# A change to a kernel

A Trainium2 kernel in Tile. Each change is traced through the code before it is run; then its result is given, and at the end why.

## The inputs

From the reference program:

~~~python
D_MODEL = 1024
BATCH = 1
SEQ = 512
DEPTH = 1
N_HEADS = 8
HEAD_DIM = 64
N_KV_HEADS = 2
IDX_HEADS = 8
IDX_DIM = 64
TOPK_MAX = 256
Q_BLOCK = 64
N_BUCKETS = 32
MAX_DISTANCE = 128
D_RNN = D_MODEL
N_RNN_BLOCKS = 8
RNN_BLOCK = D_RNN // N_RNN_BLOCKS
RNN_CONV = 4
LRU_C = 8.0
D_FF = 2816
FFN_CONV = 3
EPS = 1e-6
ATTN_WIDTH = N_HEADS * HEAD_DIM
KV_WIDTH = N_KV_HEADS * HEAD_DIM
SPLITS = (ATTN_WIDTH, KV_WIDTH, KV_WIDTH, IDX_HEADS * IDX_DIM, IDX_DIM, IDX_HEADS, D_RNN, D_RNN, D_MODEL, D_MODEL)
N_IN = 5448
kernel_name = "hybrid_dsa_rglru_convffn_block"
_drawn_inputs = setup_inputs
def setup_inputs(seed: int = 0) -> dict:
    key = jax.random.key(seed)
    ks = jax.random.split(key, 32)
    f32 = jnp.float32
    def nrm(k, shape, scale):
        return jax.random.normal(k, shape, f32) * scale
    L = DEPTH
    a0 = jax.random.uniform(ks[13], (L, D_RNN), f32, 0.9, 0.999)
    p = a0 ** (1.0 / LRU_C)
    lam = jnp.log(p) - jnp.log1p(-p)
    return {
        "x": nrm(ks[0], (BATCH, SEQ, D_MODEL), 1.0),
        "c": nrm(ks[1], (BATCH, D_MODEL), 1.0),
        "w_ada": nrm(ks[2], (L, D_MODEL, 6 * D_MODEL), D_MODEL ** -0.5),
        "b_ada": nrm(ks[3], (L, 6 * D_MODEL), 0.02),
        "g_mix": 1.0 + nrm(ks[4], (L, D_MODEL), 0.02),
        "w_in": nrm(ks[5], (L, D_MODEL, N_IN), D_MODEL ** -0.5),
        "b_in": nrm(ks[6], (L, N_IN), 0.01),
        "rel_bias": nrm(ks[7], (N_BUCKETS, N_HEADS), 0.5),
        "conv_rnn_w": nrm(ks[8], (L, RNN_CONV, D_RNN), RNN_CONV ** -0.5),
        "conv_rnn_b": nrm(ks[9], (L, D_RNN), 0.01),
        "w_rg": nrm(ks[10], (L, N_RNN_BLOCKS, RNN_BLOCK, RNN_BLOCK), RNN_BLOCK ** -0.5),
        "b_rg": nrm(ks[11], (L, D_RNN), 0.01),
        "w_ig": nrm(ks[12], (L, N_RNN_BLOCKS, RNN_BLOCK, RNN_BLOCK), RNN_BLOCK ** -0.5),
        "b_ig": nrm(ks[14], (L, D_RNN), 0.01),
        "lru_lambda": lam,
        "w_o_attn": nrm(ks[15], (L, ATTN_WIDTH, D_MODEL), ATTN_WIDTH ** -0.5),
        "w_o_rnn": nrm(ks[16], (L, D_RNN, D_MODEL), D_RNN ** -0.5),
        "w_out": nrm(ks[17], (L, D_MODEL, D_MODEL), D_MODEL ** -0.5),
        "g_ffn": 1.0 + nrm(ks[18], (L, D_MODEL), 0.02),
        "w_up": nrm(ks[19], (L, D_MODEL, 2 * D_FF), D_MODEL ** -0.5),
        "conv_ffn_w": nrm(ks[20], (L, FFN_CONV, 2 * D_FF), FFN_CONV ** -0.5),
        "conv_ffn_b": nrm(ks[21], (L, 2 * D_FF), 0.01),
        "w_down": nrm(ks[22], (L, D_FF, D_MODEL), D_FF ** -0.5),
        "g_final": 1.0 + nrm(ks[23], (D_MODEL,), 0.02),
    }
def setup_inputs(seed=0):
    import zlib
    import numpy as np
    out = dict(_drawn_inputs(seed))
    spreads = {}
    factors = {'g_mix': 3.336,
     'b_in': 4.363,
     'conv_rnn_b': 5.063,
     'b_rg': 41.531,
     'b_ig': 24.481,
     'g_ffn': 5.802,
     'conv_ffn_b': 25.825,
     'g_final': 8.503}
    for name, (base, spread) in spreads.items():
        noise = np.random.default_rng([zlib.crc32(name.encode()), seed]).standard_normal(out[name].shape)
        drawn = base * np.exp(spread * noise) if base else spread * noise
        out[name] = __import__('jax').numpy.asarray(drawn.astype(out[name].dtype))
    for name, factor in factors.items():
        out[name] = (out[name] * factor).astype(out[name].dtype)
    return out
~~~

## The kernel

This version passes the check below. Parts that the changes do not touch are left out, as marked.

~~~python
import math
from contextlib import ExitStack
import numpy as np
import concourse.bass as bass
import concourse.tile as tile
from concourse import mybir
from concourse._compat import with_exitstack
from concourse.masks import make_identity
F32 = mybir.dt.float32
F32R = mybir.dt.float32r
AF = mybir.ActivationFunctionType
ALU = mybir.AluOpType
D = 1024
S = 512
KT = D // 128
TT = S // 128
D_FF = 2816
FT = D_FF // 128
EPS = 1e-6
NSEL = 128
N_BUCKETS = 32
MAX_DISTANCE = 128
OFF_Q, OFF_K, OFF_V, OFF_QI, OFF_KI, OFF_XR, OFF_YR, OFF_GA, OFF_GB = (
    0, 512, 640, 768, 1280, 1352, 2376, 3400, 4424)
FILL = -3.0e38
TAKEN = -3.4e38
MASKED = -1.0e30
G0 = [("xr", j) for j in range(4)] + [("yr", j) for j in range(3)]
REST = [("yr", 3), ("qi", 0), ("xr", 4), ("qi", 1), ("yr", 4), ("qi", 2), ("xr", 5), ("qi", 3), ("yr", 5), ("kw", 0),
        ("xr", 6), ("k", 0), ("yr", 6), ("v", 0), ("xr", 7), ("q", 0), ("yr", 7), ("q", 1), ("q", 2), ("q", 3)]
REST += [("gb", j) for j in range(8)] + [("ga", j) for j in range(8)]
TILES = G0 + REST
SLOTS = {"W": 3, "w": 6, "t": 75, "b": 8}
SHAPES = {"W": [128, 2048], "w": [128, 1024], "t": [128, 512], "b": [128, 512]}
INFLATE = 1.6
HORIZON = 40.0
EARLY = 3
LAST = 5
ADA0 = 24
ISTEP = {1: 8.0, 2: 36.0, 3: 75.0}
IW = {1: 18.0, 2: 30.0, 3: 45.0}
ASTEP = {0: 62.0, 1: 80.0, 2: 105.0, 3: 145.0}
AW = [8.0, 10.0, 14.0, 17.0]
def tile_columns(kind, j):
    if kind == "q":
        return list(range(OFF_Q + 64 * j, OFF_Q + 64 * j + 64)) + \
            list(range(OFF_Q + 64 * (j + 4), OFF_Q + 64 * (j + 4) + 64))
    if kind == "kw":
        return list(range(OFF_KI, OFF_KI + 72)) + [-1] * 56
    base = {"k": OFF_K, "v": OFF_V, "qi": OFF_QI, "xr": OFF_XR, "yr": OFF_YR,
            "ga": OFF_GA, "gb": OFF_GB}[kind]
    return list(range(base + 128 * j, base + 128 * j + 128))
_COLS = {}
# ... lines 54 to 58 left out
NCOLS = _n
class Buf:
    def __init__(self, kind, shape, dtype, name, reserve=0):
        self.kind, self.shape, self.dtype, self.name, self.reserve = kind, tuple(shape), dtype, name, reserve
        self.real = None
        self.users = []
        self.first = None
        self.left = 0
        self.end = 0.0
    def __getitem__(self, idx):
        return View(self, self.box(idx), ())[idx]
    def box(self, idx=()):
        if not isinstance(idx, tuple):
            idx = (idx,)
        out = []
        for d, n in enumerate(self.shape):
            i = idx[d] if d < len(idx) else slice(None)
            out.append((i, i + 1) if isinstance(i, int) else i.indices(n)[:2])
        return out
    @property
    def all(self):
        return View(self, self.box(), ())
class View:
    def __init__(self, buf, box, ops):
        self.buf, self.bx, self.ops = buf, box, ops
    def _add(self, f):
        return View(self.buf, self.bx, self.ops + (f,))
    def __getitem__(self, idx):
        return self._add(lambda a: a[idx])
    def bitcast(self, dt):
        return self._add(lambda a: a.bitcast(dt))
    def rearrange(self, s, **kw):
        return self._add(lambda a: a.rearrange(s, **kw))
    def ap(self):
        a = self.buf.real
        for f in self.ops:
            a = f(a)
        return a
def vw(a):
    return a.all if isinstance(a, Buf) else a
def real(a):
    if isinstance(a, Buf):
        return a.real
    return a.ap() if isinstance(a, View) else a
def overlap(a, b):
    return all(x[0] < y[1] and y[0] < x[1] for x, y in zip(a, b))
SETS = {"Exp": (0,), "Tanh": (0, 2, 11, 18), "Sigmoid": (2,), "Sqrt": (3,), "Gelu_apprx_tanh": (11,), "Silu": (18,)}
# ... lines 106 to 108 left out
LAT = {"pe": {"pe": 0.0, "act": 0.2, "dve": 0.2, "pool": 0.2, "sp": 0.2},
# ... lines 110 to 113 left out
class Plan:
    def __init__(self):
        self.ops = []
        self.fix = None
        self.soft = None
        self.hor = HORIZON
        self.after = 0.0
    def op(self, engs, reads, writes, emit, func=None, hold=(), n=1, tag="", follow=None):
        o = Op()
        o.engs, o.emit, o.func = engs, emit, func
        o.n, o.tag = n, tag
        o.soft, o.hor, o.after = self.soft, self.hor, self.after
        o.idx, o.fixed, o.succ = len(self.ops), self.fix, []
        deps, bufs = {follow} - {None}, []
        o.weak = set()
        for is_w, vs in ((False, reads), (True, writes)):
            for v in vs:
                if v is None or not isinstance(v, (Buf, View)):
                    continue
                v = vw(v)
                b = v.buf
                for box, w, p in b.users:
                    if (w or is_w) and overlap(box, v.bx):
                        deps.add(p)
        for is_w, vs in ((False, reads), (True, writes)):
            for v in vs:
                if v is None or not isinstance(v, (Buf, View)):
                    continue
                v = vw(v)
                v.buf.users.append((v.bx, is_w, o))
                if v.buf not in bufs:
                    bufs.append(v.buf)
        bufs += hold
        deps.discard(o)
        for b in bufs:
            if b.first is None:
                b.first = o
            elif b.kind in SLOTS and b.first not in deps:
                o.weak.add(b.first)
        deps.discard(o)
        o.weak -= deps
        deps |= o.weak
        o.deps, o.bufs = deps, bufs
        for p in deps:
            p.succ.append(o)
        self.ops.append(o)
        return o
    def order(self):
# ... lines 162 to 197 left out
        def slot_time(o, now):
# ... lines 199 to 204 left out
            for k, (n, r) in need.items():
                q = fifo[k]
                if k in ("W", "w"):
                    if q[0] is not o:
                        return None
                elif r:
                    i = 0
                    while i < r and i < len(q) and q[i] is not o:
# ... lines 213 to 304 left out
def block_kernel(ctx: ExitStack, tc: tile.TileContext, x, cols, wada1, wada2, win0, win, wgate,
                 wo_rnn, wo_attn, w_out, w_up, w_down, rows, rel_bias, onehot, out):
    nc = tc.nc
    const = ctx.enter_context(tc.tile_pool(name="const", bufs=1))
    pools = {"W": ctx.enter_context(tc.tile_pool(name="big", bufs=SLOTS["W"])),
             "w": ctx.enter_context(tc.tile_pool(name="wpool", bufs=SLOTS["w"])),
             "t": ctx.enter_context(tc.tile_pool(name="tp", bufs=SLOTS["t"])),
             "s": ctx.enter_context(tc.tile_pool(name="sm", bufs=24)),
             "b": ctx.enter_context(tc.tile_pool(name="pp", bufs=SLOTS["b"], space=bass.MemoryType.PSUM)),
             "d": ctx.enter_context(tc.tile_pool(name="dr", bufs=1, space=bass.MemoryType.DRAM)),
             "c": const}
    P = Plan()
    uid = [0]
    def buf(kind, shape, dtype, name, reserve=0):
        uid[0] += 1
        return Buf(kind, shape, dtype, f"{name}_{uid[0]}", reserve)
    def t2(dt=F32, shape=(128, 512), name="t"):
        return buf("t", shape, dt, name, 10)
    def bank(reserve=0):
        return buf("b", (128, 512), F32, "ps", reserve)
    def small(shape=(128, 8), name="s"):
        return buf("s", shape, F32, name)
    def cst(shape, name):
        return buf("c", shape, F32, name)
    def alloc(b):
        if b.real is None:
            tag = {"c": b.name, "s": f"s{b.shape[1]}", "d": b.name}.get(b.kind, b.kind)
            b.real = pools[b.kind].tile(list(b.shape), b.dtype, name=b.name, tag=tag)
    def width(v):
        v = vw(v)
        n = 1
        for lo, hi in v.bx[1:]:
            n *= hi - lo
        return n
    def is_ps(v):
        return isinstance(v, (Buf, View)) and vw(v).buf.kind == "b"
    ENG = {"dve": nc.vector, "pool": nc.gpsimd, "act": nc.scalar}
    def dma(dst, src, nbytes, reads=()):
        P.op({"sp": max(0.5, nbytes / 360e3)}, list(reads), [dst],
             lambda e: nc.sync.dma_start(real(dst), src() if callable(src) else src))
    def act(dst, src, func, bias=0.0, scale=1.0, accum=None, hold=()):
        n = width(src)
        cost = 0.04 + 0.00094 * n + 0.093 * sum(isinstance(v, (Buf, View)) for v in (bias, scale, accum))
        kw = {}
        def emit(e):
            if isinstance(bias, (Buf, View)) or bias:
                kw["bias"] = real(bias)
            if isinstance(scale, (Buf, View)) or scale != 1.0:
                kw["scale"] = real(scale)
            if accum is not None:
                kw["accum_out"] = real(accum)
            nc.scalar.activation(real(dst), real(src), func, **kw)
        P.op({"act": cost}, [src, bias, scale], [dst, accum], emit, func=func.name, hold=hold, n=1 + (accum is not None), tag="act")
    def tt(dst, a, b, op, engs=("dve",)):
        n = max(width(a), width(b))
        c = {"dve": 0.07 + 0.00104 * n, "pool": 0.03 + 0.00234 * n}
        P.op({e: c[e] for e in engs}, [a, b], [dst],
             lambda e: ENG[e].tensor_tensor(real(dst), real(a), real(b), op=op), tag="tt")
    def stt(dst, a, s, b, op0, op1):
        n = width(dst)
        P.op({"dve": 0.07 + 0.00116 * n}, [a, s, b], [dst],
             lambda e: nc.vector.scalar_tensor_tensor(real(dst), real(a), real(s), real(b), op0=op0, op1=op1), tag="stt")
    def ts(dst, a, s1, s2, op0, op1=None, engs=("dve",)):
        n = width(dst)
        per = 0.00104 if is_ps(a) else 0.00053
        c = {"dve": 0.07 + per * n + 0.06 * sum(isinstance(v, (Buf, View)) for v in (s1, s2)),
             "pool": 0.05 + 0.0014 * n}
        kw = {} if op1 is None else {"op1": op1}
        P.op({e: c[e] for e in engs}, [a, s1, s2], [dst],
             lambda e: ENG[e].tensor_scalar(real(dst), real(a), real(s1), real(s2), op0=op0, **kw), tag="ts")
    def affine(dst, src, scale, shift):
        n = width(dst)
        def emit(e):
            if e == "act":
                nc.scalar.activation(real(dst), real(src), AF.Identity, bias=real(shift), scale=real(scale))
            else:
                nc.vector.tensor_scalar(real(dst), real(src), real(scale), real(shift), op0=ALU.mult, op1=ALU.add)
        P.op({"act": 0.226 + 0.00094 * n, "dve": 0.19 + 0.00104 * n}, [src, scale, shift], [dst], emit, tag="aff")
    def square(junk, v, accum, engs=("act", "dve")):
        n = width(v)
        c = {"act": 0.133 + 0.00094 * n, "dve": 0.07 + 0.00104 * n}
        def emit(e):
            if e == "act":
                nc.scalar.activation(real(junk), real(v), AF.Square, accum_out=real(accum))
            else:
                nc.vector.scalar_tensor_tensor(real(junk), real(v), 1.0, real(v), op0=ALU.mult, op1=ALU.mult,
                                               accum_out=real(accum))
        P.op({e: c[e] for e in engs}, [v], [junk, accum], emit, n={"act": 2, "dve": 1}, tag="sq")
    def scaled(dst, src, s):
        n = width(src)
        def emit(e):
            if e == "act":
                nc.scalar.activation(real(dst), real(src), AF.Copy, scale=real(s))
            else:
                nc.vector.tensor_scalar(real(dst), real(src), real(s), None, op0=ALU.mult)
        P.op({"act": 0.133 + 0.00094 * n, "dve": 0.13 + 0.00053 * n}, [src, s], [dst], emit, tag="sc")
    def vop(cost, reads, writes, fn, eng="dve", n=1):
        P.op({eng: cost}, reads, writes, lambda e: fn(), n=n, tag="vop")
    def mm(group):
        cost = 0.0
        reads, writes = [], []
        for ps, a, b, st, sp in group:
            n = width(b)
            fp = vw(b).buf.dtype == F32
            cost += max(0.107, 0.00042 * n) if not fp else max(0.214, 0.00168 * n)
            reads += [a, b]
            writes.append(ps)
        def emit(e):
            for ps, a, b, st, sp in group:
                nc.tensor.matmul(real(ps), real(a), real(b), start=st, stop=sp)
        P.op({"pe": cost}, reads, writes, emit, n=sum(1 + (vw(g[2]).buf.dtype == F32) for g in group), tag="mm")
    def mm3(ps, wh, wl, xh, xl, first, last):
        mm([(ps, wh, xh, first, False), (ps, wh, xl, False, False), (ps, wl, xh, False, last)])
    def mm_pair(two):
        group = []
        for k, (a, b) in enumerate(((1, 3), (1, 4), (2, 3))):
            group += [(t[0], t[a], t[b], k == 0, k == 2) for t in two]
        mm(group)
    def transposes(ps, srcs, follow=None):
        def emit(e):
            for i, s in enumerate(srcs):
                nc.tensor.transpose(real(ps[:, i * 128:(i + 1) * 128]), real(s), real(ident))
        return P.op({"pe": 0.109 * len(srcs)}, list(srcs) + [ident], [ps[:, :128 * len(srcs)]], emit, n=len(srcs),
                    tag="tr", follow=follow)
    def split(hi, lo, full, engs=("dve",)):
        act(hi, full, AF.Copy, hold=[vw(lo).buf])
        tt(lo, full, vw(hi).bitcast(F32), ALU.subtract, engs)
    clock = [16.0]
    def planned(us):
        P.fix = clock[0]
        clock[0] += us
    ct = cst((128, NCOLS), "ct")
    def col(name, j=0, n=1):
        o, w = _COLS[name]
        return ct[:, o + j:o + j + n]
    P.soft = -60.0
    dma(ct, cols, 128 * 4 * NCOLS)
    P.soft = None
    ident, ones, mhalf = cst((128, 128), "ident"), cst((128, 128), "ones"), cst((128, 1), "mhalf")
    def mk_ident():
        nc.gpsimd.memset(real(ident), 0.0)
        nc.gpsimd.affine_select(real(ident), real(ident), pattern=[[-1, 128]], compare_op=ALU.not_equal, fill=1.0,
                                base=0, channel_multiplier=1)
    vop(0.5, [], [ident], mk_ident, "pool", 2)
    vop(0.15, [], [ones], lambda: nc.vector.memset(real(ones), 1.0))
    vop(0.05, [], [mhalf], lambda: nc.vector.memset(real(mhalf), -0.5))
    xt = [[t2(name="x") for _ in range(2)] for _ in range(TT)]
    for t in range(TT):
        for h in range(2):
            P.soft = -59.0 + 2 * t + h
            dma(xt[t][h], x[t * 128:(t + 1) * 128, h * 512:(h + 1) * 512], 1 << 18)
    P.soft = 0.0
    csil, crow = cst((128, 8), "csil"), cst((128, 1024), "crow")
    act(csil, col("c", 0, 8), AF.Silu)
    for h in range(2):
        ps = bank()
        for k in range(4):
            dg = t2(shape=(128, 128), name="dg")
            ts(dg, ident, csil[:, 4 * h + k:4 * h + k + 1], None, ALU.mult, engs=("dve", "pool"))
            mm([(ps[:, k * 128:(k + 1) * 128], ones, dg, True, True)])
        act(crow[:, h * 512:(h + 1) * 512], ps, AF.Copy)
    P.soft = None
    def rstd_of(halves):
        parts = [small((128, 1), "ss") for _ in halves]
        ms = small((128, 1), "ms")
        for h, v in enumerate(halves):
            square(t2(name="junk")[:, :width(v)], v, parts[h])
            if h == 0:
                ts(ms, parts[0], 1.0 / D, EPS, ALU.mult, ALU.add)
            else:
                stt(ms, parts[h], 1.0 / D, ms, ALU.mult, ALU.add)
        r = small((128, 1), "rstd")
        vop(0.46, [ms, mhalf], [r],
            lambda: nc.gpsimd.tensor_tensor(real(r), real(ms), real(mhalf), op=ALU.pow), "pool")
        return r
    def normed(halves, after=0.0):
        r = rstd_of(halves)
        o = [t2(name="xs") for _ in range(2)]
        scaled(o[0], halves[0], r)
        P.after = after
        scaled(o[1], halves[1], r)
        P.after = 0.0
        return o
    def dots(dst, raw, e):
        r = raw[:, e, :]
        vop(1.3, [r, crow], [r, dst], lambda: nc.vector.scalar_tensor_tensor(
            real(r), real(r), 1.0, real(crow), op0=ALU.mult, op1=ALU.mult, accum_out=real(dst)))
    sc1p, modc = cst((128, 16), "sc1p"), cst((128, 32), "modc")
    ts(sc1p[:, 0:8], col("b_ada", 8, 8), 1.0, None, ALU.add)
    ts(sc1p[:, 8:16], col("b_ada", 32, 8), 1.0, None, ALU.add)
    def block_of(src, t, kt):
        return src[t][kt // 4][:, (kt % 4) * 128:(kt % 4) * 128 + 128]
    last_tr = [None]
    def modulate(src, kt, scale, shift):
        ps = bank(7)
        last_tr[0] = transposes(ps, [block_of(src, t, kt) for t in range(TT)], last_tr[0])
        full = t2(name="xf")
        act(full, ps, AF.Identity, scale=scale, bias=shift)
        hi, lo = t2(F32R, name="xh"), t2(F32R, name="xl")
        split(hi, lo, full)
        return hi, lo
    xs = [normed(xt[t], 14.0) for t in range(TT)]
    xn = []
    g0ps = [bank() for _ in G0]
    n0 = len(G0) * 128
    for kt in range(KT):
# ... lines 511 to 526 left out
        dots(sc, raw, 1)
        stt(modc[:, 8 + kt:9 + kt], sc, sc1p[:, kt:kt + 1], col("g_mix", kt), ALU.add, ALU.mult)
        dots(sh, raw, 0)
        tt(modc[:, kt:kt + 1], sh, col("b_ada", kt), ALU.add)
# ... lines 531 to 536 left out
        xn.append(modulate(xs, kt, modc[:, 8 + kt:9 + kt], modc[:, kt:kt + 1]))
        for n in range(len(G0)):
            c = slice(n % 4 * 128, n % 4 * 128 + 128)
            planned(0.65)
            mm3(g0ps[n], ws[n // 4][0][:, c], ws[n // 4][1][:, c], xn[kt][0], xn[kt][1], kt == 0, kt == KT - 1)
            P.fix = None
    P.after = 30.0
    sp8 = cst((128, 16), "sp8")
    lam = col("lam", 0, 8)
    u1, s1, s2, q1, mx = (cst((128, 8), n) for n in ("u1", "s1", "s2", "q1", "mx"))
    stt(u1, lam, -1.0, lam, ALU.mult, ALU.max)
    act(u1, u1, AF.Exp, scale=-1.0)
    ts(s1, u1, 2.0, None, ALU.add)
    vop(0.12, [s1], [s1], lambda: nc.vector.reciprocal(real(s1), real(s1)))
    tt(s1, s1, u1, ALU.mult)
    tt(s2, s1, s1, ALU.mult)
    ts(q1, s2, 1.0 / 19.0, None, ALU.mult)
    for n in (17, 15, 13, 11, 9, 7, 5, 3):
        stt(q1, q1, 1.0 / n, s2, ALU.add, ALU.mult)
    stt(q1, q1, 1.0, s1, ALU.add, ALU.mult)
    ts(mx, lam, -1.0, 0.0, ALU.mult, ALU.max)
    stt(mx, q1, 2.0, mx, ALU.mult, ALU.add)
    ts(sp8[:, 0:8], mx, 8.0, None, ALU.mult)
    ts(sp8[:, 8:16], mx, -8.0, None, ALU.mult)
    cbias, cedge, bw = cst((128, 8), "cbias"), cst((128, 24), "cedge"), cst((128, 32), "bw")
    for k in range(4):
        tt(bw[:, 8 * k:8 * k + 8], col("cw", 8 * k, 8), col("b_xr", 0, 8), ALU.mult)
    edge = [cedge.all.rearrange("p (j k) -> p k j", k=3)[:, k, :] for k in range(3)]
    ts(edge[2], bw[:, 0:8], 1.0, None, ALU.mult)
    tt(edge[1], bw[:, 0:8], bw[:, 8:16], ALU.add)
    tt(edge[0], edge[1], bw[:, 16:24], ALU.add)
    tt(cbias, edge[0], bw[:, 24:32], ALU.add)
    tt(cbias, cbias, col("cb", 0, 8), ALU.add)
    P.after = 0.0
    P.soft = 50.0
    graw = buf("W", (128, 8, 256), F32, "graw")
    dma(graw, wgate, 1 << 20)
    wg = []
    for a in range(4):
        hi, lo = t2(F32R, (128, 2, 256), "wgh"), t2(F32R, (128, 2, 256), "wgl")
        split(hi, lo, graw[:, 2 * a:2 * a + 2, :])
        wg.append((hi, lo))
    P.soft = None
    byname = {e: (e[0], e[1], win, n // 2, n % 2, KT) for n, e in enumerate(REST)}
    order = [byname[e] for e in REST if e[0] not in ("ga", "gb")]
    order += [byname["gb", j] for j in range(8)] + [byname["ga", j] for j in range(8)]
    order += [("wr", j, wo_rnn, j // 2, j % 2, KT) for j in range(8)]
    order += [("wa", j, wo_attn, j // 2, j % 2, 4) for j in range(8)]
    raws = {}
    def wtile(src, c, sub, nk):
        key = (id(src), c)
        if key not in raws:
            raws[key] = buf("W", (128, nk, 256), F32, "wr")
            dma(raws[key], src[c], 128 * nk * 256 * 4)
        hi, lo = buf("w", (128, nk, 128), F32R, "wh"), buf("w", (128, nk, 128), F32R, "wl")
        split(hi, lo, raws[key][:, :, sub * 128:(sub + 1) * 128])
        return hi, lo
    def proj(hi, lo, rhs, nk):
        ps = bank()
        for k in range(nk):
            planned(0.65)
            mm3(ps, hi[:, k, :], lo[:, k, :], rhs[k][0], rhs[k][1], k == 0, k == nk - 1)
            P.fix = None
        return ps
    bidx = {t: n for n, t in enumerate(TILES)}
    def bcol(kind, j):
        return col("b_in", bidx[kind, j])
    def evac_full(ps, kind, j):
        f = t2(name=kind)
        act(f, ps, AF.Identity, bias=bcol(kind, j))
        return f
    def evac_split(ps, kind, j):
        hi, lo = t2(F32R, name=kind + "h"), t2(F32R, name=kind + "l")
        act(hi, ps, AF.Identity, bias=bcol(kind, j))
        stt(lo, ps, bcol(kind, j), vw(hi).bitcast(F32), ALU.add, ALU.subtract)
        return hi, lo
    R = {}
    def rnn_x(j, ps):
        P.soft = clock[0] + 10.0
        xc = t2(name="xc")
        act(xc, ps, AF.Identity, scale=col("cw", 24 + j), bias=cbias[:, j:j + 1])
        for k in (2, 1, 0):
            s = 3 - k
            stt(xc[:, s:], ps[:, :S - s], col("cw", 8 * k + j), xc[:, s:], ALU.mult, ALU.add)
        tt(xc[:, 0:3], xc[:, 0:3], cedge[:, 3 * j:3 * j + 3], ALU.subtract)
        R[j] = xc
    yg = {}
    rnn = [None] * 8
    def take_y(j, ps):
        P.soft = clock[0] + 10.0
        yg[j] = evac_full(ps, "yr", j)
    def rnn_batch(js):
        base = clock[0] + 2.0
        def at(us):
            P.soft, P.hor = base + us, 1.0
        g = {}
        at(0.0)
        for j in js:
            xc = R[j]
            hi, lo = t2(F32R, name="xch"), t2(F32R, name="xcl")
            split(hi, lo, xc)
            whi, wlo = wg[j // 2]
            for e, b in ((0, "b_rg"), (1, "b_ig")):
                p = bank(2)
                c = slice(e * 128, (e + 1) * 128)
                mm3(p, whi[:, j % 2, c], wlo[:, j % 2, c], hi, lo, True, True)
                g[j, e] = t2(name="rg")
                act(g[j, e], p, AF.Sigmoid, bias=col(b, j))
            clock[0] += 1.3
        am = {}
        for j in js:
            at(5.0)
            r, u, xc = g[j, 0], g[j, 1], R[j]
            tt(u, u, xc, ALU.mult, ("dve", "pool"))
            t, a, m = t2(name="t"), t2(name="a"), t2(name="m")
            act(t, r, AF.Tanh, scale=sp8[:, j:j + 1])
            at(7.0)
            act(a, r, AF.Exp, scale=sp8[:, 8 + j:9 + j])
            tt(m, a, a, ALU.mult, ("dve", "pool"))
            stt(m, m, 1.0, t, ALU.add, ALU.mult)
            am[j] = (a, m)
        for j in js:
            a, m = am[j]
            u = g[j, 1]
            at(11.0)
            act(m, m, AF.Sqrt)
            tt(u, u, m, ALU.mult, ("dve", "pool"))
            h = t2(name="h")
            vop(0.61, [a, u], [h], lambda h=h, a=a, u=u: nc.vector.tensor_tensor_scan(
                real(h), real(a), real(u), 0.0, op0=ALU.mult, op1=ALU.add))
            y = yg[j]
            at(14.0)
            act(y, y, AF.Gelu_apprx_tanh)
            tt(y, y, h, ALU.mult, ("dve", "pool"))
            P.soft, P.hor = None, 20.0
            hi, lo = t2(F32R, name="rh"), t2(F32R, name="rl")
            split(hi, lo, y)
            rnn[j] = (hi, lo)
        P.soft, P.hor = None, HORIZON
    got = {}
    def idx_scores(i, wi):
        W = 128 * (i + 1)
        acc = t2(name="sc")
        kh, kl = got["kw", 0]
        c = slice(i * 128, (i + 1) * 128)
        for j in range(4):
            qh, ql = got["qi", j]
            pair = [(bank(2), slice(64 * e, 64 * e + 64)) for e in range(2)]
            mm_pair([(ps[:, :W], qh[r, c], ql[r, c], kh[r, :W], kl[r, :W]) for ps, r in pair])
            for e in range(2):
                h, ps = 2 * j + e, pair[e][0]
                rl = t2(name="rl")
                act(rl[:, :W], ps[:, :W], AF.Relu, scale=0.125)
                w = wi[:, 8 * i + h:8 * i + h + 1]
                if h == 0:
                    ts(acc[:, :W], rl[:, :W], w, None, ALU.mult)
                else:
                    stt(acc[:, :W], rl[:, :W], w, acc[:, :W], ALU.mult, ALU.add)
        d = acc[:, W - 128:W]
        vop(0.3, [d], [d], lambda: nc.gpsimd.affine_select(
            real(d), real(d), pattern=[[-1, 128]], compare_op=ALU.is_ge, fill=FILL, base=0, channel_multiplier=1), "pool")
        return acc
    def topk(i, acc):
        W = 128 * (i + 1)
        a = acc[:, :W]
        s0 = P.soft + 4.0
        for n in range(NSEL // 8):
            P.soft = s0 + IW[i] * n / 16
            m8 = small(name="m8")
            vop(0.07 + 0.00104 * W, [a], [m8], lambda m8=m8: nc.vector.max(real(m8), real(a)))
            vop(0.07 + 0.00104 * W, [a, m8], [a], lambda m8=m8: nc.vector.match_replace(real(a), real(m8), real(a), TAKEN))
        ts(a, a, -3.3e38, MASKED, ALU.is_gt, ALU.mult)
        return acc
    bt = []
    def bias_tables():
        rb = cst((128, 128), "rb")
        vop(0.15, [], [rb], lambda: nc.gpsimd.memset(real(rb), 0.0), "pool")
        dma(rb[:32, :8], rel_bias, 1024)
        scratch = buf("d", (8, 640), F32, "scratch")
        spread = buf("d", (128, 8 * 640), F32, "spread")
        for o, n in ((0, 512), (512, 128)):
            oh, g = t2(name="oh"), t2(name="g")
            dma(oh[:, :n], onehot[:, o:o + n], 128 * 4 * n)
            ps = bank()
            mm([(ps[:, :n], rb, oh[:, :n], True, True)])
            ts(g[:, :n], ps[:, :n], 8.0, None, ALU.mult)
            dma(scratch[:, o:o + n], lambda g=g, n=n: real(g[:8, :n]), 8 * 4 * n, [g[:8, :n]])
        dma(spread, lambda: real(scratch).rearrange("h u -> (h u)").unsqueeze(0).to_broadcast([128, 8 * 640]),
            128 * 640 * 32, [scratch])
        for h in range(0, 8, 2):
            b = t2(shape=(128, 2, 256), name="bt")
            def src(h=h):
                s0 = real(spread)[0:1, :]
                return bass.AP(tensor=s0.tensor, offset=s0.offset + 640 * h + 127 + 256,
                               ap=[[8 * 640 - 1, 128], [640, 2], [1, 256]])
            dma(b, src, 1 << 18, [spread])
            bt.extend([b[:, 0, :], b[:, 1, :]])
    def attn_probs(i, mask, g):
        W = 128 * (i + 1)
        out = []
        kh, kl = got["k", 0]
        c = slice(i * 128, (i + 1) * 128)
        s0 = P.soft
        for h in range(4 * g, 4 * g + 4):
            P.soft, P.hor = s0 + AW[i] * (h % 4) / 5.0, 5.0
            bm = t2(name="bm")
            near = min(W, 256)
            if W > near:
                ts(bm[:, :W - near], mask[:, :W - near], bt[h][:, 0:1], 1.0, ALU.add, ALU.mult, ("pool", "dve"))
            tt(bm[:, W - near:W], bt[h][:, 256 - near:], mask[:, W - near:W], ALU.add, ("pool",))
            r = slice(64 * (h // 4), 64 * (h // 4) + 64)
            qh, ql = got["q", h % 4]
            ps = bank(2)
            mm3(ps[:, :W], qh[r, c], ql[r, c], kh[r, :W], kl[r, :W], True, True)
            l = t2(name="l")
            nmax, sums = small((128, 1), "nmax"), small((128, 1), "sums")
            lw = l[:, :W]
            vop(0.07 + 0.00104 * W, [ps[:, :W], bm[:, :W]], [lw, nmax],
                lambda lw=lw, ps=ps, bm=bm, nmax=nmax: nc.vector.tensor_tensor_reduce(
                    real(lw), real(ps[:, :W]), real(bm[:, :W]), 0.125, -3.0e38, ALU.add, ALU.max, real(nmax)), n=2)
            ts(nmax, nmax, -1.0, None, ALU.mult)
            act(lw, lw, AF.Exp, bias=nmax, accum=sums)
            vop(0.07, [sums], [sums], lambda sums=sums: nc.vector.reciprocal(real(sums), real(sums)))
            act(lw, lw, AF.Copy, scale=sums)
            out.append(l)
        return out
    attn = []
    def attn_out(i, Pr, g):
        if not attn:
            for j in range(4):
                attn.append((t2(F32R, name="ah"), t2(F32R, name="al")))
        po = bank(3)
        vh, vl = got["vt"]
        for kb in range(i + 1):
            c = slice(kb * 128, (kb + 1) * 128)
            pt = bank(2)
            transposes(pt, [Pr[a][:, c] for a in range(4)])
            hi, lo = t2(F32R, name="pth"), t2(F32R, name="ptl")
            act(hi, pt, AF.Copy)
            tt(lo, pt, vw(hi).bitcast(F32), ALU.subtract)
            mm3(po, vh[:, c], vl[:, c], hi, lo, kb == 0, kb == i)
        r = slice(64 * g, 64 * g + 64)
        c = slice(i * 128, (i + 1) * 128)
        for a in range(4):
            hi, lo = attn[a]
            s = slice(a * 128, (a + 1) * 128)
            act(hi[r, c], po[r, s], AF.Copy)
            tt(lo[r, c], po[r, s], hi[r, c].bitcast(F32), ALU.subtract)
    ga_b = [[None, None], [None, None]]
    mid = []
    merged = []
    def consume(kind, j, ps):
        P.soft = clock[0] + 12.0
        take(kind, j, ps)
        P.soft = None
    def take(kind, j, ps):
        if kind == "xr":
            rnn_x(j, ps)
        elif kind == "yr":
            take_y(j, ps)
        elif kind in ("q", "qi", "k"):
            got[kind, j] = evac_split(ps, kind, j)
        elif kind == "kw":
            f = evac_full(ps, "kw", 0)
            hi, lo = t2(F32R, name="kih"), t2(F32R, name="kil")
            for b in range(2):
                r = slice(64 * b, 64 * b + 64)
                act(hi[r], f[0:64], AF.Copy)
                stt(lo[r], ps[0:64], bcol("kw", 0)[0:64], hi[0:64].bitcast(F32), ALU.add, ALU.subtract)
            got["kw", 0] = (hi, lo)
            wt = cst((128, 32), "wtok")
            p = bank(2)
            transposes(p, [f[:, t * 128:(t + 1) * 128] for t in range(TT)])
            ts(wt.all.rearrange("p (t h) -> p t h", h=8),
               p.all.rearrange("p (t c) -> p t c", c=128)[:, :, 64:72], float(np.float32(8 ** -0.5)), None, ALU.mult)
            got["wi"] = wt
        elif kind == "v":
            f = evac_full(ps, "v", 0)
            p = bank(2)
            transposes(p, [f[:, t * 128:(t + 1) * 128] for t in range(TT)])
            hi, lo = t2(F32R, name="vh"), t2(F32R, name="vl")
            act(hi, p, AF.Copy)
            tt(lo, p, vw(hi).bitcast(F32), ALU.subtract)
            got["vt"] = (hi, lo)
        elif kind in ("gb", "ga"):
            got[kind, j] = evac_full(ps, kind, j)
        elif kind == "wr":
            s = got["gb", j]
            tt(s, ps, s, ALU.mult)
            mid.append(s)
        elif kind == "wa":
            s = got["ga", j]
            tt(s, ps, s, ALU.mult)
            tt(s, s, mid[j], ALU.add, ("dve", "pool"))
            hi, lo = t2(F32R, name="mh"), t2(F32R, name="ml")
            split(hi, lo, s)
            merged.append((hi, lo))
    gcols = [cst((128, 8), "g1c"), cst((128, 8), "g2c")]
    def ada_rest(n):
        sec, q = n // 4, n % 4
        P.soft = clock[0] + 25.0
        raw = buf("W", (128, 2, 1024), F32, "wa")
        dma(raw, wada2[n], 1 << 20)
        for e in range(2):
            kt = 2 * q + e
            d = small((128, 1), "md")
            dots(d, raw, e)
            if sec in (0, 3):
                tt(gcols[sec // 3][:, kt:kt + 1], d, col("b_ada", 16 + kt + 24 * (sec // 3)), ALU.add)
            elif sec == 1:
                tt(modc[:, 16 + kt:17 + kt], d, col("b_ada", 24 + kt), ALU.add)
            else:
                stt(modc[:, 24 + kt:25 + kt], d, sc1p[:, 8 + kt:9 + kt], col("g_ffn", kt), ALU.add, ALU.mult)
        if sec in (0, 3) and q == 3:
            ps, g = bank(2), t2(shape=(128, 128), name="gt")
            P.op({"pe": 0.109}, [gcols[sec // 3], ident], [ps[:8, :128]],
                 lambda e: nc.tensor.transpose(real(ps[:8, :128]), real(gcols[sec // 3]), real(ident)), tag="tr")
            act(g[:8, :], ps[:8, :128], AF.Copy)
            line = buf("d", (8, 128), F32, "gline")
            dma(line, lambda: real(g[:8, :]), 4096, [g[:8, :]])
            for h in range(2):
                ga_b[sec // 3][h] = t2(name="ga")
                dma(ga_b[sec // 3][h], lambda h=h: real(line)[4 * h:4 * h + 4, :].rearrange("k p -> (k p)").unsqueeze(
                    0).to_broadcast([128, 512]), 1 << 18, [line])
        P.soft = None
    for n, (kind, j) in enumerate(G0):
        consume(kind, j, g0ps[n])
    ada_next = 0
    t0 = [0.0]
    masks = {}
    for i, (kind, j, src, c, sub, nk) in enumerate(order):
        if (kind, j) == ("qi", 0):
            bias_tables()
        hi, lo = wtile(src, c, sub, nk)
        rhs = {"wr": rnn, "wa": attn}.get(kind, xn)
        ps = proj(hi, lo, rhs, nk)
        consume(kind, j, ps)
        if (kind, j) == ("yr", 3):
            rnn_batch(range(0, 4))
        if (kind, j) == ("yr", 7):
            rnn_batch(range(4, 8))
        if (kind, j) == ("ga", 7):
            P.soft, P.hor = clock[0] + 1.0, 1.0
            for n in range(8):
                for e in ("gb", "ga"):
                    act(got[e, n], got[e, n], AF.Sigmoid)
            P.soft, P.hor = None, HORIZON
        if kind in ("gb", "ga"):
            clock[0] += 2.9
        if (kind, j) == ("kw", 0):
            t0[0] = clock[0]
            for t in (1, 2, 3):
                P.soft, P.hor = t0[0] + ISTEP[t], 20.0
                acc = idx_scores(t, got["wi"])
                masks[t] = topk(t, acc)
            P.soft, P.hor = None, HORIZON
        if (kind, j) == ("q", 3):
            masks[0] = t2(name="mask")
            def mk(m=masks[0]):
                nc.gpsimd.memset(real(m), 0.0)
                nc.gpsimd.affine_select(real(m[:, :128]), real(m[:, :128]), pattern=[[-1, 128]],
                                        compare_op=ALU.is_ge, fill=MASKED, base=0, channel_multiplier=1)
# ... lines 899 to 920 left out
    for t in range(TT):
        hv = []
        c = slice(t * 128, (t + 1) * 128)
        for h in range(2):
            xr_ = t2(name="xr_")
            dma(xr_, x[t * 128:(t + 1) * 128, h * 512:(h + 1) * 512], 1 << 18)
            ps = bank()
            for k in range(KT):
                planned(0.65)
                mm3(ps, merged[k][0][:, c], merged[k][1][:, c], wo[k, h][0], wo[k, h][1], k == 0, k == KT - 1)
                P.fix = None
            tt(xr_, ps, xr_, ALU.add)
# ... lines 933 to 935 left out
        for h in range(2):
            ps = bank()
            transposes(ps, [xs2[h][:, k * 128:(k + 1) * 128] for k in range(4)])
            for k in range(4):
# ... lines 940 to 942 left out
                affine(full, ps[:, k * 128:(k + 1) * 128], modc[:, 24 + kt:25 + kt], modc[:, 16 + kt:17 + kt])
                act(hi[:, c], full, AF.Copy)
                tt(lo[:, c], full, hi[:, c].bitcast(F32), ALU.subtract)
    acts = []
    half = {}
    early = []
    for n in range(EARLY):
        early.append((bank(), *wtile(w_up, n // 2, n % 2, KT)))
    for c in (slice(0, 256), slice(256, 512)):
        for ps, whi, wlo in early:
            for k in range(KT):
                planned(0.325)
                mm3(ps[:, c], whi[:, k, :], wlo[:, k, :], xn2[k][0][:, c], xn2[k][1][:, c], k == 0, k == KT - 1)
                P.fix = None
    for n in range(2 * FT):
# ... lines 958 to 966 left out
        a = t2(name="cv")
        act(a, ps, AF.Identity, scale=col("fw", 88 + n), bias=col("fb", n))
        for k in (1, 0):
            s = 2 - k
            stt(a[:, s:], ps[:, :S - s], col("fw", 44 * k + n), a[:, s:], ALU.mult, ALU.add)
        half[e] = a
        if e == 1:
# ... lines 974 to 982 left out
    for f in range(FT):
        if f % 2 == 0:
            draw = buf("W", (128, 2, 1024), F32, "wd")
            dma(draw, w_down[f // 2], 1 << 20)
        pair = []
        for h in range(2):
            r = draw[:, f % 2, h * 512:(h + 1) * 512]
            tt(r, r, ga_b[1][h], ALU.mult)
            hi, lo = t2(F32R, name="dh"), t2(F32R, name="dl")
            split(hi, lo, r)
            pair.append((hi, lo))
        dsplit.append(pair)
    for h in range(2):
        dma(gfin[h], rows[0:1, h * 512:(h + 1) * 512].to_broadcast([128, 512]), 1 << 18)
    dps = [[bank(2) for _ in range(2)] for _ in range(TT)]
    def down(ps, t, h, f, n, first, last):
        c = slice(t * 128, (t + 1) * 128)
        hi, lo = dsplit[f][h]
        planned(0.00127 * (n.stop - n.start))
        mm3(ps[:, n], acts[f][0][:, c], acts[f][1][:, c], hi[:, n], lo[:, n], f == first, f == last)
        P.fix = None
    full = slice(0, 512)
    tail = FT - LAST
    for f in range(FT - LAST):
# ... lines 1007 to 1011 left out
    for t in range(TT):
        parts, outs = [], []
        for h in range(2):
            cut = (t, h) == (TT - 1, 1)
            for n in [slice(0, 256), slice(256, 512)] if cut else [full]:
                ps = bank() if cut else dps[t][h]
                for f in range(tail, FT):
                    down(ps, t, h, f, n, tail if cut else 0, FT - 1)
# ... lines 1020 to 1043 left out
def _bucket(n):
    n = np.maximum(n, 0)
    max_exact = N_BUCKETS // 2
    nf = np.maximum(n, 1).astype(np.float32)
    large = max_exact + (np.log(nf / np.float32(max_exact)) / np.float32(math.log(MAX_DISTANCE / max_exact))
                         * np.float32(N_BUCKETS - max_exact)).astype(np.int32)
    large = np.minimum(large, N_BUCKETS - 1)
    return np.where(n < max_exact, n, large)
def _onehot():
    b = _bucket(511 - np.arange(640))
    m = np.zeros((128, 640), np.float32)
    m[b, np.arange(640)] = 1.0
    return m
def _colmajor(v):
    return np.ascontiguousarray(v.reshape(-1, 128).T)
def _pack_cols(w, cols):
    K = w.shape[0]
    c = np.asarray(cols)
    m = np.zeros((K, len(c)), w.dtype)
    ok = c >= 0
    m[:, ok] = w[:, c[ok]]
    return m
def _chunk(m, width):
    K, N = m.shape
    return np.ascontiguousarray(m.reshape(K // 128, 128, N // width, width).transpose(2, 1, 0, 3))
# ... lines 1069 to 1101 left out
_ORDER = ["x", "cols", "wada1", "wada2", "win0", "win", "wgate", "wo_rnn", "wo_attn", "w_out", "w_up", "w_down",
          "rows", "rel_bias", "onehot"]
def kernel(**inputs):
    import concourse.bacc as _bacc
    from concourse.bass_utils import run_bass_kernel_spmd as _run
    lay = _layout({k: np.asarray(v) for k, v in inputs.items()})
    nc = _bacc.Bacc("TRN2", target_bir_lowering=False, num_devices=1)
    arrays, args = {}, []
    for name in _ORDER:
        a = lay[name]
        arrays[f"in_{name}_dram"] = a
        args.append(nc.dram_tensor(f"in_{name}_dram", a.shape, mybir.dt.from_np(a.dtype), kind="ExternalInput").ap())
    o = nc.dram_tensor("out_0_dram", (S, D), F32, kind="ExternalOutput").ap()
# ... lines 1115 to 1119 left out
~~~

## The check

Each version is built for the chip and then run in the instruction-level simulator with its race detector on. The run must end, and the outputs must be finite and agree with the reference within bounds. A version can fail by a data race, a semaphore race, a deadlock, NaN or inf, wrong values, a read of memory that it has not written, or a refusal by the build. The simulator fills memory that was never written with NaN and refuses most reads of bytes that still belong to an earlier tile. Tile gives a tile its slot at its first write; tiles of one tag take their slots in the order in which the code first writes them, while other ready work may be reordered; a deadlock over slots is found when the kernel is built. The race detector takes semaphore waits and drains, with what follows from them, as order. Queue order serves between TensorE's matmuls and transposes, except in the row-tile case below; on another engine it does not order a compute instruction's write after an earlier compute instruction's read, whatever the distance. It also counts as data races, when nothing orders them, two engines on one PSUM bank and 32-partition quadrant, reads included; two matmuls from different row tiles of one tiling mode into one bank and quadrant; and two Pool instructions in which different Q7 cores both read or both write the same 16 partitions, the cores being counted from each operand's start partition. A wait on an engine's compute instruction covers its earlier compute instructions. Most reads of SBUF or PSUM bytes last written under another tensor's name are refused, padding included.

## Change 1, to the kernel above

~~~diff
--- before.py
+++ after.py
@@ -415,11 +415,8 @@
         P.op({"pe": cost}, reads, writes, emit, n=sum(1 + (vw(g[2]).buf.dtype == F32) for g in group), tag="mm")
     def mm3(ps, wh, wl, xh, xl, first, last):
         mm([(ps, wh, xh, first, False), (ps, wh, xl, False, False), (ps, wl, xh, False, last)])
-    def mm_pair(two):
-        group = []
-        for k, (a, b) in enumerate(((1, 3), (1, 4), (2, 3))):
-            group += [(t[0], t[a], t[b], k == 0, k == 2) for t in two]
-        mm(group)
+    def mm2(ps, w, xh, xl):
+        mm([(ps, w, xh, True, False), (ps, w, xl, False, True)])
     def transposes(ps, srcs, follow=None):
         def emit(e):
             for i, s in enumerate(srcs):
@@ -605,10 +602,21 @@
         f = t2(name=kind)
         act(f, ps, AF.Identity, bias=bcol(kind, j))
         return f
-    def evac_split(ps, kind, j):
+    HALF = (slice(0, 64), slice(64, 128))
+    def evac_stack(ps, kind, j):
+        out = []
+        for e in range(2):
+            a, b = HALF[e], HALF[1 - e]
+            v = t2(F32R, name=kind)
+            act(v[a], ps[a], AF.Identity, bias=bcol(kind, j)[a])
+            stt(v[b], ps[a], bcol(kind, j)[a], v[a].bitcast(F32), ALU.add, ALU.subtract)
+            out.append(v)
+        return out
+    def evac_twice(ps, kind, r):
         hi, lo = t2(F32R, name=kind + "h"), t2(F32R, name=kind + "l")
-        act(hi, ps, AF.Identity, bias=bcol(kind, j))
-        stt(lo, ps, bcol(kind, j), vw(hi).bitcast(F32), ALU.add, ALU.subtract)
+        for b in HALF:
+            act(hi[b], ps[r], AF.Identity, bias=bcol(kind, 0)[r])
+            stt(lo[b], ps[r], bcol(kind, 0)[r], hi[r].bitcast(F32), ALU.add, ALU.subtract)
         return hi, lo
     R = {}
     def rnn_x(j, ps):
@@ -680,11 +688,9 @@
         kh, kl = got["kw", 0]
         c = slice(i * 128, (i + 1) * 128)
         for j in range(4):
-            qh, ql = got["qi", j]
-            pair = [(bank(2), slice(64 * e, 64 * e + 64)) for e in range(2)]
-            mm_pair([(ps[:, :W], qh[r, c], ql[r, c], kh[r, :W], kl[r, :W]) for ps, r in pair])
             for e in range(2):
-                h, ps = 2 * j + e, pair[e][0]
+                h, ps = 2 * j + e, bank(2)
+                mm2(ps[:, :W], got["qi", j][e][:, c], kh[:, :W], kl[:, :W])
                 rl = t2(name="rl")
                 act(rl[:, :W], ps[:, :W], AF.Relu, scale=0.125)
                 w = wi[:, 8 * i + h:8 * i + h + 1]
@@ -734,7 +740,7 @@
     def attn_probs(i, mask, g):
         W = 128 * (i + 1)
         out = []
-        kh, kl = got["k", 0]
+        kh, kl = got["k", 0][g]
         c = slice(i * 128, (i + 1) * 128)
         s0 = P.soft
         for h in range(4 * g, 4 * g + 4):
@@ -744,10 +750,8 @@
             if W > near:
                 ts(bm[:, :W - near], mask[:, :W - near], bt[h][:, 0:1], 1.0, ALU.add, ALU.mult, ("pool", "dve"))
             tt(bm[:, W - near:W], bt[h][:, 256 - near:], mask[:, W - near:W], ALU.add, ("pool",))
-            r = slice(64 * (h // 4), 64 * (h // 4) + 64)
-            qh, ql = got["q", h % 4]
             ps = bank(2)
-            mm3(ps[:, :W], qh[r, c], ql[r, c], kh[r, :W], kl[r, :W], True, True)
+            mm2(ps[:, :W], got["q", h % 4][g][:, c], kh[:, :W], kl[:, :W])
             l = t2(name="l")
             nmax, sums = small((128, 1), "nmax"), small((128, 1), "sums")
             lw = l[:, :W]
@@ -794,16 +798,13 @@
             rnn_x(j, ps)
         elif kind == "yr":
             take_y(j, ps)
-        elif kind in ("q", "qi", "k"):
-            got[kind, j] = evac_split(ps, kind, j)
+        elif kind in ("q", "qi"):
+            got[kind, j] = evac_stack(ps, kind, j)
+        elif kind == "k":
+            got["k", 0] = [evac_twice(ps, "k", r) for r in HALF]
         elif kind == "kw":
             f = evac_full(ps, "kw", 0)
-            hi, lo = t2(F32R, name="kih"), t2(F32R, name="kil")
-            for b in range(2):
-                r = slice(64 * b, 64 * b + 64)
-                act(hi[r], f[0:64], AF.Copy)
-                stt(lo[r], ps[0:64], bcol("kw", 0)[0:64], hi[0:64].bitcast(F32), ALU.add, ALU.subtract)
-            got["kw", 0] = (hi, lo)
+            got["kw", 0] = evac_twice(ps, "kw", HALF[0])
             wt = cst((128, 32), "wtok")
             p = bank(2)
             transposes(p, [f[:, t * 128:(t + 1) * 128] for t in range(TT)])
~~~

### Trace

1. The hunks in order.
- Hunk 1 replaces `mm_pair` by `mm2`: two matmuls, `w`·`xh` with start and `w`·`xl` with stop, into one PSUM slice.
- Hunk 2 replaces `evac_split` by `evac_stack` (two "t" tiles, each holding one head's high and low parts on opposite partition halves) and `evac_twice` (one half of `ps` written to both halves of `hi` and `lo`). Both touch the projection bank, `bcol` and tag "t".
- Hunk 3: `idx_scores` takes one `bank(2)` per head and contracts over 128 partitions.
- Hunks 4 and 5: `attn_probs` picks `got["k", 0][g]` and `got["q", h % 4][g]`, and calls `mm2`.
- Hunk 6: `take` routes q and qi to `evac_stack`, k to two `evac_twice` calls, kw to one.

2. Arithmetic of `mm2`. The stationary `v[:, c]` is [128, 128] and holds qh on half `a` and ql on half `b`. The moving `kh[:, :W]` holds the same 64 rows of high key on both halves. The first matmul gives qh·kh + ql·kh. The second gives qh·kl + ql·kl. The total is the three old terms plus ql·kl, so slightly more exact. W runs 128, 256, 384, 512, which is at most one bank. The `True, False` then `False, True` flags form one accumulation group per fresh bank.

3. Head mapping.
- Indexer: tile ("qi", j) has columns `base + 128 * j` onward. Half e is therefore head `2 * j + e`, matching `got["qi", j][e]`. For j=0, e=0 this is head 0; for j=3, e=1 it is head 7 on `ps[64:128]`.
- Attention: `tile_columns("q", j)` puts head j on rows 0–63 and head j+4 on rows 64–127. For h=1, g=0 the operand is `got["q", 1][0]`; for h=7, g=1 it is `got["q", 3][1]`, which is head 7.
- Keys: `[evac_twice(ps, "k", r) for r in HALF]` gives entry g from KV head g. The old `r` used `h // 4`, which equals g over `range(4 * g, 4 * g + 4)`.

All three maps agree with the old code.

4. Written before read.
- `evac_stack`, e=0: `act` writes `v[0:64]`; `stt` reads it and writes `v[64:128]`.
- `evac_stack`, e=1: `act` writes `v[64:128]`; `stt` writes `v[0:64]`. All 512 columns of both halves are written before `mm2` reads `[:, c]`.
- `evac_twice` with r=0:64: trip b=0:64 writes `hi[0:64]` by `act`, then `stt` reads `hi[0:64]` and writes `lo[0:64]`. Trip b=64:128 writes `hi[64:128]`, and `stt` reads `hi[0:64]` again. This case closes on program order.
- `evac_twice` with r=64:128 (k, g=1): the first trip has b=0:64. `act(hi[b], ps[r], ...)` writes `hi[0:64]` only. The next line, `stt(lo[b], ps[r], ..., hi[r].bitcast(F32), ...)`, reads `hi[64:128]`. Has anything written those partitions? The only writer is the `act` of the second trip, which is recorded later.

5. Can the planner turn that order round? In `Plan.op` an edge is added when `(w or is_w) and overlap(box, v.bx)`, taken against earlier users only.
- `box` turns `hi[64:128]` into (64,128) by (0,512), and `bitcast` keeps the box.
- The first `stt` finds one earlier user of `hi`, a write of (0,64), which does not overlap. It gets only the weak edge to `b.first`, since "t" is in `SLOTS`, and the tile is thus allocated.
- The second `act` writes (64,128) and overlaps the recorded read, so `deps.add(p)` places it after that `stt`.

The body of `order` is partly left out; the printed edges make the read precede the write in any emission that respects `deps`. Tile then sees a read followed by a write and orders them as write-after-read. So the `stt` reads 64 partitions × 2048 bytes of `hi` that this tile has not written.

6. What those bytes hold. Tag "t" has 75 slots. Before ("k", 0) the code has created 8 `x` tiles, 8 `dg`, 8 `junk`, 8 `xs` and 24 from `modulate`, which is 56. Then come 8 `wg` tiles, `rnn_batch(range(0, 4))` with 10 per j (40), and the tiles of `idx_scores`. That is well past 75, so the slot has most likely held an earlier tile, and the simulator refuses such a read. A fresh slot would hold NaN there, and the read would still be one of memory never written. The damage would be `lo[0:64]` for KV head 1, feeding `mm2` for heads 4–7.

7. Operand legality, which the build meets earlier. The Trainium skill (VectorE: DVE Perf Modes) says the back end refuses a `scalar_tensor_tensor` whose SBUF inputs, pointer scalar included, start on different partitions. It also says two SBUF tensor inputs in different quadrants can hang the engine.
- `evac_stack`: the scalar is `bcol[a]` and in1 is `v[a]`, with the same start, 0 or 64.
- `evac_twice`: the scalar is `bcol[r]` and in1 is `hi[r]`, again equal.
- in0 is the only PSUM input, on the same partitions, so there is one SBUF tensor input and one PSUM input.
- The output can start on the other half. The rule compares inputs only. A write from 0:64 to 64:128 is the form of the removed `stt(lo[r], ps[0:64], ...)`. The reverse direction, from 64:128 to 0:64, is new, as is an `act` reading PSUM across halves. On those the Trainium skill does not say, so a refusal there stays a small open risk.
- `bcol(...)[r]` slices a View in dim 0, giving a [64, 1] pointer.

8. PSUM conflicts. `act` and `stt` read the same `ps[a]`, the same bank and quadrants, from two engines. The Trainium skill (PSUM — Partial Sum Buffer) counts read against read as a collision. In `evac_stack` each `stt` depends on its `act` through `v[a]`. The remaining same-bank pairs, such as the second `act` of `evac_twice` against the first `stt`, are serialised by Tile's bank tracking within one tensor. Removing `mm_pair` and the `r` slices of `attn_probs` removes the 64-row tiles, so no two row tiles share a bank any more. No hand-written wait goes with the removed blocks.

9. Slots. q and qi still take two "t" tiles per j, and kw three. k goes from 2 to 4 tiles, which is two more long-lived slots of 75. `idx_scores` still takes 8 banks per call, now first written one at a time. `slot_time` and `pick` are partly left out, so no slot deadlock can be derived; the printed lines show only this small growth.

10. Weighing. Steps 2 and 3 find the mathematics and the indexing sound. The build risks of steps 7 and 9 are possible only. The read in steps 4 to 6 is certain on every schedule, because the planner's own edge puts the writer of `hi[64:128]` after its first reader. The forecast is that the kernel builds and the simulator stops at the first `stt` of `evac_twice(ps, "k", HALF[1])` on a read of unwritten or stale bytes. NaN carried into heads 4–7 is the lesser alternative.

Verdict before the run: it reads memory that it has not written, or goes out of bounds (chance of passing: 3 in 100).

### Result

The version read memory that it had not written, or went out of bounds.

~~~text
RuntimeError: Attempt to read data for sbuf tensor kh_420_1353 (id: 289) accessed memory that's potentially conflicting with
  - rg_211_826 (line 332, id: 208)
~~~

## Trying a fix

Steps 4 to 6 found this fault: `kh_420_1353` is `hi` of `evac_twice(ps, "k", HALF[1])`, and `rg_211_826` is the earlier tile whose bytes remain in its slot. A repair that keeps the `hi[r]` read must write both halves before any such read; reading `hi[b]` would separate its start from `bcol(kind, 0)[r]`.

~~~diff
--- before.py
+++ after.py
@@ -617,4 +617,5 @@
         for b in HALF:
             act(hi[b], ps[r], AF.Identity, bias=bcol(kind, 0)[r])
+        for b in HALF:
             stt(lo[b], ps[r], bcol(kind, 0)[r], hi[r].bitcast(F32), ALU.add, ALU.subtract)
         return hi, lo
~~~

Both `act` calls are now recorded before either `stt`, so the planner's edge makes each read of `hi[r]` follow its write, for r of 0:64 and 64:128 alike. The tiles, their first-write order and the operand starts stay the same. The build already accepted the cross-half writes. The remaining risk is a fault after this read: the attention values that the first failure hid. Chance of passing: 88 in 100.

The patched version passed the check.

The run confirms that recording both `act` calls before the two `stt` calls removes the refused read, and that nothing behind it fails the check; the patched version was not run on a chip. The patch cures the fault and keeps the whole change. The try's "must write both halves" asks for more than the fault needs: it is enough that `hi[r]` is written before the first `stt`, and for `HALF[0]` the old order already did that. That the emission keeps the planner's edges rests on lines of `order` that are left out. `evac_stack` needs no mending.

## Why change 1 failed

The rule comes from the check: most reads of bytes that still belong to an earlier tile are refused, this `stt`'s read of `hi[r]` among them, and where the read is recorded before the write, the planner orders the write behind it. Before the change, `evac_split` wrote all of `hi` first, and the kw loop always read `hi[0:64]`, written on its first trip. By the code a chip would be harmed too (not run): `lo[0:64]` would subtract stale data.

The trace in hindsight. Step 4 decided it by running r = 64:128 by hand; step 5 fixed the order, and step 6's counts (56, 8, 40) hold. Step 8 is false in "no two row tiles share a bank any more": none did before, since `mm_pair` was given one `bank(2)` per half and `attn_probs` took one `bank(2)` per head. Steps 5 and 9 rested on left-out parts of `order` and `slot_time`; step 9 calls `pick` partly left out, but nothing of it is printed. Step 6 guessed a reused slot, which the message confirms. The failing run reached the simulator, so the build refused neither the cross-half writes of step 7 nor the slots of step 9; the patched version keeps both. The trace named no second fault, and the patched version showed none.

To carry over. When a helper fills a tile part by part in a loop and reads from that tile in the same loop, run the first trip for each argument that it is called with. Check that every slice read from the tile being filled has already been written by then.
